# RMSNorm: load and store schedule reworked, with some loads on the ScalarE DMA queue, a reordered final pair of groups, and a store held behind a load

A Trainium2 kernel in Tile, reviewed for correctness before it was run.

## The reference

~~~python
import numpy as np
def setup_inputs():
    batch, seq, dim = 16, 1024, 512
    return {
        "x": np.random.randn(batch, seq, dim).astype(np.float32),
        "gamma": np.ones(dim, dtype=np.float32),
    }
def reference(x: np.ndarray, gamma: np.ndarray) -> np.ndarray:
    eps = 1e-5
    rms = np.sqrt(np.mean(x ** 2, axis=-1, keepdims=True) + eps)
    return (x / rms * gamma).astype(np.float32)
import numpy as _np_drawn
_drawn = setup_inputs
def setup_inputs():
    _np_drawn.random.seed(118808517)
    return _drawn()
~~~

## The kernel before

This version passed the check below.

~~~python
from contextlib import ExitStack
import concourse.bass as bass
import concourse.tile as tile
from concourse import bass_utils, mybir
from concourse._compat import with_exitstack
@with_exitstack
def kernel_body(
    ctx: ExitStack,
    tc: tile.TileContext,
    x: bass.AP,
    gamma: bass.AP,
    out: bass.AP,
):
    nc = tc.nc
    P = nc.NUM_PARTITIONS
    eps = 1e-5
    fp32 = mybir.dt.float32
    AF = mybir.ActivationFunctionType
    OP = mybir.AluOpType
    xf = x.flatten_outer_dims()
    of = out.flatten_outer_dims()
    N, D = xf.shape
    R = 32
    assert N == 4 * P * R
    xv = xf.rearrange("(t p r) d -> t p r d", p=P, r=R)
    ov = of.rearrange("(t p r) d -> t p r d", p=P, r=R)
    ctx.enter_context(tc.manual_schedule())
    nc.scalar.addr_align(128, offset=0, max_nops=0)
    const = ctx.enter_context(tc.tile_pool(name="const", bufs=1))
    stats = ctx.enter_context(tc.tile_pool(name="stats", bufs=9))
    psum = ctx.enter_context(tc.tile_pool(name="psum", bufs=1, space=bass.MemoryType.PSUM))
    slots = [const.tile([P, R, D], fp32, name=f"slot{i}") for i in range(3)]
    before_scale = []
    def load(t, slot, r0, r1):
        dma = nc.sync.dma_start(out=slots[slot][:, r0:r1], in_=xv[t][:, r0:r1])
        before_scale.append((slot, r0, r1, dma))
    def store(t, slot, r0, r1):
        dma = nc.sync.dma_start(out=ov[t][:, r0:r1], in_=slots[slot][:, r0:r1])
        before_scale.append((slot, r0, r1, dma))
    gamma_row = const.tile([1, D], fp32)
    pieces = (0, D)
    load(0, 0, 0, 1)
    load(0, 0, 1, 16)
    for c0, c1 in zip(pieces, pieces[1:]):
        nc.sync.dma_start(out=gamma_row[:, c0:c1], in_=gamma.unsqueeze(0)[:, c0:c1])
    load(0, 0, 16, 32)
    load(1, 1, 0, 16)
    load(1, 1, 16, 32)
    ones_col = const.tile([1, P], fp32)
    nc.gpsimd.memset(ones_col, 1.0)
    gamma_psum = psum.tile([P, 1, D], fp32, name="gamma_psum")
    nc.tensor.matmul(gamma_psum[:, 0], ones_col, gamma_row, start=True, stop=True)
    gamma_b = const.tile([P, 1, D], fp32)
    eps_t = const.tile([P, 1], fp32)
    nc.gpsimd.memset(eps_t, eps)
    table = const.tile([P, 1], fp32)
    nc.scalar.activation(out=table, in_=eps_t, func=AF.Sqrt)
    groups = [
        (0, 0, 16, (7, 9), 6),
        (0, 16, 16, (7, 9), 7),
        (1, 0, 16, (7, 5, 4), 7),
        (1, 16, 16, (7, 5, 4), 7),
        (2, 0, 16, (7, 5, 4), 7),
        (2, 16, 16, (7, 5, 4), 7),
        (3, 0, 16, (7, 5, 4), 7),
        (3, 16, 16, (7, 5, 4), 3),
    ]
    slot_of = [0, 1, 2, 0]
    def square_sums(ss, t, g, r, m, k):
        if m == 9:
            sq = slots[2][:, 23:32, :]
        else:
            home, name, most = ((psum, "sq_psum", 7), (const, "sq_sbuf", 5))[k % 2]
            sq = home.tile([P, most, D], fp32, name=name)
        rows = slots[slot_of[t]][:, g + r : g + r + m, :]
        nc.scalar.activation(out=sq[:, :m], in_=rows, func=AF.Square)
        nc.vector.tensor_reduce(
            out=ss[:, r : r + m, 0], in_=sq[:, :m], axis=mybir.AxisListType.X, op=OP.add
        )
    def inverse_rms(ss, n):
        nc.scalar.activation(out=ss[:, :n, 0], in_=ss[:, :n, 0], func=AF.Sqrt, bias=eps_t, scale=1.0 / D)
        nc.vector.reciprocal(out=ss[:, :n, 0], in_=ss[:, :n, 0])
        return ss
    def scale_by_pool(rstd, t, g, n, share):
        part = slots[slot_of[t]][:, g + n - share : g + n, :]
        by_row = rstd[:, n - share : n].to_broadcast([P, share, D])
        nc.gpsimd.tensor_tensor(out=part, in0=part, in1=by_row, op=OP.mult)
        last = nc.gpsimd.tensor_tensor(
            out=part, in0=part, in1=gamma_b.to_broadcast([P, share, D]), op=OP.mult
        )
        before_scale.append((slot_of[t], g + n - share, g + n, last))
    def scale(rstd, t, g, r0, r1):
        x = slots[slot_of[t]]
        for r in range(r0, r1):
            nc.scalar.activation(out=x[:, g + r, :], in_=x[:, g + r, :], func=AF.Copy, scale=rstd[:, r])
    def times_gamma(t, g, r0, r1):
        part = slots[slot_of[t]][:, g + r0 : g + r1, :]
        scaled = nc.vector.tensor_tensor(
            out=part, in0=part, in1=gamma_psum.to_broadcast([P, r1 - r0, D]), op=OP.mult
        )
        for slot, b0, b1, earlier in before_scale:
            if slot == slot_of[t] and b0 < g + r1 and g + r0 < b1:
                tc.declare_no_dep(scaled.ins, earlier.ins, reason="ScalarE waited for it before it scaled these rows")
    def transfers(t, g):
        if (t, g) == (0, 0):
            load(2, 2, 0, 16)
            load(2, 2, 16, 32)
        elif (t, g) == (0, 16):
            store(0, 0, 0, 16)
            store(0, 0, 16, 32)
            load(3, 0, 0, 16)
            load(3, 0, 16, 32)
        elif (t, g) == (1, 16):
            store(1, 1, 0, 32)
        elif (t, g) == (2, 16):
            store(2, 2, 0, 32)
        elif (t, g) == (3, 0):
            store(3, 0, 0, 16)
        elif (t, g) == (3, 16):
            store(3, 0, 16, 32)
    def pieces_of(group):
        t, g, n, pieces, share = group
        ss = stats.tile([P, 16, 1], fp32, name="ss")
        r = 0
        todo = []
        for k, m in enumerate(pieces):
            todo.append((ss, t, g, r, m, k))
            r += m
        return ss, todo
    ss, todo = pieces_of(groups[0])
    for piece in todo:
        square_sums(*piece)
    rstd = inverse_rms(ss, groups[0][2])
    nc.scalar.copy(out=gamma_b[:, 0], in_=gamma_psum[:, 0])
    for k, group in enumerate(groups):
        t, g, n, pieces, share = group
        mine = n - share
        half = (mine + 1) // 2
        ahead = groups[k + 1 :][:1]
        ss, todo = pieces_of(ahead[0]) if ahead else (None, [])
        scale_by_pool(rstd, t, g, n, share)
        for piece in todo[:2]:
            square_sums(*piece)
        scale(rstd, t, g, 0, half)
        for piece in todo[2:]:
            square_sums(*piece)
        scale(rstd, t, g, half, mine)
        times_gamma(t, g, 0, mine)
        transfers(t, g)
        for nxt in ahead:
            rstd = inverse_rms(ss, nxt[2])
_INS = ['x', 'gamma']
_OUTS = [((16, 1024, 512), 'float32')]
def kernel(**inputs):
    import numpy as _np
    import concourse.bacc as _bacc
    import concourse.tile as _tile
    from concourse import mybir as _mybir
    from concourse.bass_utils import run_bass_kernel_spmd as _run
    nc = _bacc.Bacc("TRN2", target_bir_lowering=False, num_devices=1)
    arrays, args = {}, []
    for name in _INS:
        a = _np.ascontiguousarray(inputs[name])
        if a.dtype.kind in "iu":
            a = a.astype(_np.int64)
        arrays[f"in_{name}_dram"] = a
        args.append(nc.dram_tensor(f"in_{name}_dram", a.shape, _mybir.dt.from_np(a.dtype), kind="ExternalInput").ap())
    for i, (shape, dtype) in enumerate(_OUTS):
        dt = _mybir.dt.from_np(_np.dtype(dtype))
        args.append(nc.dram_tensor(f"out_{i}_dram", shape, dt, kind="ExternalOutput").ap())
    with _tile.TileContext(nc) as tc:
        kernel_body(tc, *args)
    r = _run(nc, [arrays], core_ids=[0])
    got = tuple(r.results[0][f"out_{i}_dram"] for i in range(len(_OUTS)))
    return got[0]
~~~

## The change

The change brings slot 2's first half in at the start and moves three later loads to the ScalarE queue, placed between compute steps, so the SyncE queue carries the early loads and the stores. Tile 3's upper half is now processed before its lower half, matching the order in which slot 0's halves are stored and reloaded. The first store of tile 1 is tied to the landing of a tile 3 load, so that the load gets bandwidth first. Arithmetic and scratch buffers stay as they were.

~~~diff
--- before.py
+++ after.py
@@ -30,23 +30,31 @@
     stats = ctx.enter_context(tc.tile_pool(name="stats", bufs=9))
     psum = ctx.enter_context(tc.tile_pool(name="psum", bufs=1, space=bass.MemoryType.PSUM))
     slots = [const.tile([P, R, D], fp32, name=f"slot{i}") for i in range(3)]
     before_scale = []
-    def load(t, slot, r0, r1):
-        dma = nc.sync.dma_start(out=slots[slot][:, r0:r1], in_=xv[t][:, r0:r1])
+    def load(t, slot, r0, r1, queue=nc.sync):
+        dma = queue.dma_start(out=slots[slot][:, r0:r1], in_=xv[t][:, r0:r1])
         before_scale.append((slot, r0, r1, dma))
-    def store(t, slot, r0, r1):
+        return dma
+    def store(t, slot, r0, r1, behind=None):
         dma = nc.sync.dma_start(out=ov[t][:, r0:r1], in_=slots[slot][:, r0:r1])
+        if behind is not None:
+            tc.add_manual_dep(
+                dma.ins,
+                behind.ins.name,
+                mybir.DependencyInfo(mybir.DependencyClass.Sync, mybir.DependencyReason.DATA),
+                reason="the store is issued when this load has landed",
+            )
         before_scale.append((slot, r0, r1, dma))
     gamma_row = const.tile([1, D], fp32)
     pieces = (0, D)
     load(0, 0, 0, 1)
     load(0, 0, 1, 16)
     for c0, c1 in zip(pieces, pieces[1:]):
         nc.sync.dma_start(out=gamma_row[:, c0:c1], in_=gamma.unsqueeze(0)[:, c0:c1])
     load(0, 0, 16, 32)
-    load(1, 1, 0, 16)
-    load(1, 1, 16, 32)
+    load(1, 1, 0, 32)
+    load(2, 2, 0, 16)
     ones_col = const.tile([1, P], fp32)
     nc.gpsimd.memset(ones_col, 1.0)
     gamma_psum = psum.tile([P, 1, D], fp32, name="gamma_psum")
     nc.tensor.matmul(gamma_psum[:, 0], ones_col, gamma_row, start=True, stop=True)
@@ -61,10 +69,10 @@
         (1, 0, 16, (7, 5, 4), 7),
         (1, 16, 16, (7, 5, 4), 7),
         (2, 0, 16, (7, 5, 4), 7),
         (2, 16, 16, (7, 5, 4), 7),
-        (3, 0, 16, (7, 5, 4), 7),
-        (3, 16, 16, (7, 5, 4), 3),
+        (3, 16, 16, (7, 5, 4), 7),
+        (3, 0, 16, (7, 5, 4), 3),
     ]
     slot_of = [0, 1, 2, 0]
     def square_sums(ss, t, g, r, m, k):
         if m == 9:
@@ -100,25 +108,27 @@
         )
         for slot, b0, b1, earlier in before_scale:
             if slot == slot_of[t] and b0 < g + r1 and g + r0 < b1:
                 tc.declare_no_dep(scaled.ins, earlier.ins, reason="ScalarE waited for it before it scaled these rows")
-    def transfers(t, g):
-        if (t, g) == (0, 0):
-            load(2, 2, 0, 16)
-            load(2, 2, 16, 32)
-        elif (t, g) == (0, 16):
+    late = {}
+    def loads_amid(t, g, step):
+        if (t, g, step) == (0, 16, 1):
+            load(2, 2, 16, 32, queue=nc.scalar)
+        elif (t, g, step) == (1, 16, 2):
+            late[3] = load(3, 0, 16, 32, queue=nc.scalar)
+        elif (t, g, step) == (2, 0, 0):
+            load(3, 0, 0, 16, queue=nc.scalar)
+    def stores(t, g):
+        if (t, g) == (0, 16):
+            store(0, 0, 16, 32)
             store(0, 0, 0, 16)
-            store(0, 0, 16, 32)
-            load(3, 0, 0, 16)
-            load(3, 0, 16, 32)
         elif (t, g) == (1, 16):
-            store(1, 1, 0, 32)
+            store(1, 1, 0, 16, behind=late[3])
+            store(1, 1, 16, 32)
         elif (t, g) == (2, 16):
             store(2, 2, 0, 32)
-        elif (t, g) == (3, 0):
-            store(3, 0, 0, 16)
-        elif (t, g) == (3, 16):
-            store(3, 0, 16, 32)
+        elif t == 3:
+            store(3, 0, g, g + 16)
     def pieces_of(group):
         t, g, n, pieces, share = group
         ss = stats.tile([P, 16, 1], fp32, name="ss")
         r = 0
@@ -140,14 +150,17 @@
         ss, todo = pieces_of(ahead[0]) if ahead else (None, [])
         scale_by_pool(rstd, t, g, n, share)
         for piece in todo[:2]:
             square_sums(*piece)
+        loads_amid(t, g, 0)
         scale(rstd, t, g, 0, half)
+        loads_amid(t, g, 1)
         for piece in todo[2:]:
             square_sums(*piece)
+        loads_amid(t, g, 2)
         scale(rstd, t, g, half, mine)
         times_gamma(t, g, 0, mine)
-        transfers(t, g)
+        stores(t, g)
         for nxt in ahead:
             rstd = inverse_rms(ss, nxt[2])
 _INS = ['x', 'gamma']
 _OUTS = [((16, 1024, 512), 'float32')]
~~~

## The check

The check is the build for the chip, then a run in the instruction-level simulator with its race detector on. The run must end, and the outputs must be finite and agree with the reference within bounds. The ways it can end:

A. it passes
B. a data race: two accesses to the same memory (SBUF, PSUM or DRAM) that nothing orders, a PSUM bank conflict among them
C. a semaphore race: a wait that different increments can meet, or an increment or clear that is not ordered with a wait and can change what the wait sees
D. deadlock or hang: instructions wait on each other for ever, whether the build finds the cycle, the simulator stops, or the run times out
E. NaN or inf turns up in an output or on the way
F. wrong values: finite, but they differ from the reference by more than the check allows
G. a read of memory that was never written or still holds another tile's data, or an access out of bounds
H. the build refuses the kernel: no space, an operand or instruction that the hardware rules do not allow, or a check of the builder such as low-precision accumulation
I. the chip stops the program with an error

## The review, before the run

**Slot 2, scratch against load.** The `m == 9` pieces of groups 0 and 1 use `slots[2][:, 23:32, :]` as scratch, written by ScalarE and read by a VectorE reduce. The new early `load(2, 2, 0, 16)` touches rows 0–15 only, so it is disjoint. `load(2, 2, 16, 32, queue=nc.scalar)` fires at `(0, 16, 1)`, in trip k=1. Both 9-row pieces were traced earlier, in the prologue and trip k=0. Tile therefore sees the WAR on the reduce and the WAW on the Square. From trip k=1 on every group uses `(7, 5, 4)`, so nothing uses the scratch again.

**Slot 0 reuse.** `store(0, 0, 16, 32)` and `store(0, 0, 0, 16)` are traced at the end of k=1. The reload of rows 16–31 is traced at k=3 step 2, and rows 0–15 at k=4 step 0. Each reload covers exactly the rows of one earlier store, so the ScalarE-queue DMA waits on that store's completion. The reads follow: squares of (3,16) run in k=5 and squares of (3,0) in k=6. The swapped `groups` entries agree with this order.

**`declare_no_dep` in `times_gamma`.** This deserves the least trust, because it removes VectorE's direct waits on DMAs and on Pool. Its claim needs ScalarE to have waited for each listed access.
- Every row of a group is read by a ScalarE Square after its load, and VectorE then depends on ScalarE's `scale` of the same rows.
- For (3,16), rows 16–24 list the tile 0 load, the tile 0 store and the tile 3 load. Square waits for the reload, and the reload waited for the store.
- For (3,0), share is now 3, so VectorE covers rows 0–12. Those overlap the old Pool rows 10–15 of (0,0). The chain Pool → store → reload → Square → scale → VectorE orders them.
- Slots 1 and 2 list only their loads on the rows concerned.

**Issuing from ScalarE.** A DMA trigger is not ordered behind queued ScalarE work by position alone. Tile tracks sequencers and DMA completions apart from engines. The hazards here are with VectorE reads and completed stores, which need explicit waits in any case. Square's wait on a load from its own queue is a DMA semaphore wait and is not elided.

**Deadlock.** SyncE order is six initial transfers (five x loads and gamma), two tile 0 stores, two tile 1 stores, the tile 2 store, then two tile 3 stores. `store(1, 1, 0, 16, behind=late[3])` waits for a load traced earlier in the same trip, which waits for `store(0, 0, 16, 32)`, already ahead on SyncE. Each edge points backward in program order, so there is no cycle. `late[3]` is set at `(1, 16, 2)`, before `stores(1, 16)` reads it.

**Manual dependency.** The arguments are the dependent instruction, then the predecessor's name. That agrees with the reason string. The `Sync` class is the only builder feature not exercised before.

**DMA semaphores.** There are 16 DMAs before and after. If eight hardware lanes rotate in program order, each carries two. Examples are the load of tile 0 rows 1–15 then `late[3]`, and the slot 2 upper load then the store of (3,16). In each pair the first is waited for, directly or through a compute chain, before the second is issued, so 16 and 32 are unambiguous.

**Coverage.** Tiles 0, 1 and 3 are stored in two halves and tile 2 whole. Every row is stored once, after its `times_gamma` and Pool work.

**Space and shapes.** The pools are untouched: three 64 KiB slots plus small tiles, and eight PSUM banks. The 64 KiB-per-partition run of `load(1, 1, 0, 32)` equals that of the former slot 1 store.

**Numerics.** These are the same operations; only the share split of tile 3 moves between engines.

A 0.88, B 0.04, C 0.02, D 0.02, E 0.003, F 0.01, G 0.005, H 0.02, I 0.002

Forecast: A

## The result

The version passed the check. It also gave the right result on a Trainium2 chip.

## Which parts matter

Each of these was run through the same check:

- the change without its part at lines 47 to 48 (from `load(1, 1, 0, 16)`) of the kernel before: read memory that it had not written, or went out of bounds ("RuntimeError: Attempt to read data for sbuf tensor slot2_69 (id: 8) accessed memory that's uninitialized")
- the change without its part at lines 65 to 66 (from `(3, 0, 16, (7, 5, 4), 7),`) of the kernel before: passed the check

## Why

**Slot 2's lower half is now loaded once, at the start.** The change removes both slot 2 loads from the old `transfers` and puts `load(2, 2, 0, 16)` among the first transfers. The run that leaves lines 47 to 48 of the kernel before as they were shows how much rests on that line. It failed with an uninitialized read of `slot2_69`, because nothing else loads rows 0–15 of slot 2. By code order the first reader would be the Square of group (2, 0), traced in trip k=3. The message names the tensor, not the row or the trip.

**The same load must stop short of the scratch rows.** Pieces with `m == 9` use `slots[2][:, 23:32, :]`, in the prologue and in trip k=0. The early load covers rows 0–15, so the two are disjoint. An early load of rows 0–31 in place of both slot 2 loads would be overwritten by squares in rows 23–31 and give wrong values (not run).

**The upper half comes after the last scratch use.** `load(2, 2, 16, 32, queue=nc.scalar)` is traced in trip k=1, at step 1. The last 9-row reduce is traced in trip k=0, so Tile sees a write after a read and makes the load wait. ScalarE has already met that reduce: `inverse_rms` at the end of trip k=0 reads the sums it wrote. Tracing this load before trip k=0's `square_sums` calls would let scratch overwrite it (not run).

**Slot 0 is reloaded only after it is stored.** Both tile 0 stores are traced at the end of trip k=1. The reloads of rows 16–31 and rows 0–15 follow in trips k=3 (step 2) and k=4 (step 0). Each reload covers the rows of exactly one store and waits for it.

Both reloads precede trip k=5, where the squares of the first tile 3 group begin. The order of the two tile 3 groups therefore does not decide correctness. The run with the old order and shares passed, so that part is scheduling only.

**The removed VectorE waits are covered by a chain.** `declare_no_dep` drops the waits of `times_gamma` on earlier DMAs and Pool work over the same rows. For (3, 0) with share 3, VectorE covers rows 0–12, which overlap Pool's old rows 10–15 of (0, 0).

The order that remains is Pool, store, reload, ScalarE's Square, ScalarE's `scale`, then VectorE. The reload's issue from ScalarE adds nothing by itself; Square must still wait for its completion. The race detector accepted this, and it also accepted the other split in the second run.

**The manual edge points backward.** In code order, the SyncE store of tile 0's upper half comes first. The ScalarE load kept in `late[3]` comes second, and `store(1, 1, 0, 16, behind=late[3])` third. The store of tile 1 waits for the load, and the load waits for the tile 0 store, so there is no cycle.

Suppose the two arguments of `add_manual_dep` were swapped (not run). The load, earlier in ScalarE's order, would wait for the store of tile 1's rows 0–15. All compute on those rows belongs to group (1, 0) and is traced by the end of trip k=2, ahead of the load, so the data edges close no cycle; the load would come after the store, against the intent. Had the held store covered rows 16–31, it would wait for trip k=3's `times_gamma`, which waits for `scale(rstd, t, g, half, mine)`, which stands behind the load on ScalarE: a deadlock. Whether the builder accepts an edge to a later instruction is not shown.

The edge is not needed for correct data: the load writes slot 0 and the store reads slot 1.

**What is not settled.** No run drops the manual edge, the ScalarE queue or the `declare_no_dep` lines alone. The pass does not show that the edge delays the store, nor that the new schedule is faster. How DMAs are assigned to semaphores is not shown.

## On a chip

The chip run gave the right result, so nothing is left open on correctness for the execution that was made. The Trainium skill's page "DMA: Bandwidth & Descriptors" says that DMAs issued from SP and ACT share the same 16 engines and need not complete in FIFO order, so one run shows only some of the possible timings. No time was shown, so the gain that the new schedule aims at is open.

## The review in hindsight

The forecast of A was right. The deciding steps were the row counts: the early load is disjoint from the 9-row scratch, and each slot 0 reload matches one earlier store. The chain "Pool → store → reload → Square → scale → VectorE" for the overlapping rows 10–12 then closed the risk from `declare_no_dep`. The failed run without the early load fits the review's tracing of slot 2.

Two points are looser than they should be. "The `Sync` class is the only builder feature not exercised before" is too narrow: the kernel before has no `add_manual_dep` call at all, and no DMA issued from `nc.scalar`. "The swapped `groups` entries agree with this order" is true, but it does not say that the old order is safe too. Both reloads are traced before trip k=5, which shows it, and the second run confirmed it. Neither point affected the verdict.

The deadlock check was sound. It did not separate the manual edge, which protects no shared memory, from the edges that protect slot 0.

## What to carry to other kernels

When a change moves loads within a schedule, list every row range of every buffer and confirm that each is still loaded, for every tile it holds, before that tile's first reader; one dropped load here became an uninitialized read. Check a load moved earlier against any borrowed scratch in the same buffer, by row number. Where waits have been declared away, rebuild the full chain for every overlapping range, and do not take the issuing queue for an ordering: the Trainium skill's page "DMA: Bandwidth & Descriptors" gives the completion semaphore as the ordering to rely on.
